# A change to a kernel

A Trainium2 kernel in Tile. Each change is traced through the code before it is run; then its result is given, and at the end why.

## The inputs

From the reference program:

~~~python
D_MODEL = 1024
BATCH = 1
SEQ = 256
DEPTH = 2
HEAD_DIM = 64
RWKV_HEADS = 8
RWKV_DIM = RWKV_HEADS * HEAD_DIM
DECAY_LORA = 64
ICLR_LORA = 64
GATE_LORA = 128
GA_Q_HEADS = 8
GA_KV_HEADS = 2
WA_Q_HEADS = 8
WA_KV_HEADS = 2
WINDOW = 128
BLOCK = 128
GRID_W = 64
ROPE_THETA = 10000.0
D_FF = 2816
N_BRANCH = 3
NORM_EPS = 1e-6
LNX_EPS = HEAD_DIM * 1e-5
NEG_INF = -1e30
RWKV_SPLITS = (RWKV_DIM, RWKV_DIM, RWKV_DIM, DECAY_LORA, DECAY_LORA, ICLR_LORA, ICLR_LORA, GATE_LORA)
RWKV_COLS = 3 * RWKV_DIM + 2 * DECAY_LORA + 2 * ICLR_LORA + GATE_LORA
GA_COLS = (GA_Q_HEADS + 2 * GA_KV_HEADS) * HEAD_DIM
WA_COLS = (WA_Q_HEADS + 2 * WA_KV_HEADS) * HEAD_DIM
GATE_COLS = N_BRANCH * D_MODEL
IN_COLS = RWKV_COLS + GA_COLS + WA_COLS + GATE_COLS
kernel_name = 'hybrid_rwkv7_axial_gqa_swa_macaron'
~~~

The reference program's inputs, by name, type and shape:

~~~text
x: float32 [1, 256, 1024]
ffn1_norm: float32 [2, 1024]
ffn1_w_up: float32 [2, 1024, 5632]
ffn1_w_down: float32 [2, 2816, 1024]
mix_norm: float32 [2, 1024]
w_in: float32 [2, 1024, 6528]
rwkv_mu: float32 [2, 1920]
rwkv_w0: float32 [2, 2, 512]
rwkv_w2: float32 [2, 2, 64, 512]
rwkv_a0: float32 [2, 2, 512]
rwkv_a2: float32 [2, 2, 64, 512]
rwkv_g2: float32 [2, 128, 512]
rwkv_k_k: float32 [2, 512]
rwkv_k_a: float32 [2, 512]
rwkv_r_k: float32 [2, 8, 64]
rwkv_lnx_g: float32 [2, 512]
rwkv_lnx_b: float32 [2, 512]
ga_q_norm: float32 [2, 64]
ga_k_norm: float32 [2, 64]
wa_sink: float32 [2, 8]
w_o_rwkv: float32 [2, 512, 1024]
w_o_ga: float32 [2, 512, 1024]
w_o_wa: float32 [2, 512, 1024]
w_out: float32 [2, 1024, 1024]
ffn2_norm: float32 [2, 1024]
ffn2_w_up: float32 [2, 1024, 5632]
ffn2_w_down: float32 [2, 2816, 1024]
final_norm: float32 [1024]
~~~

## The kernel

This version passes the check below. Parts that the changes do not touch are left out, as marked.

~~~python
from contextlib import ExitStack
import numpy as np
import concourse.bass as bass
import concourse.tile as tile
from concourse import mybir
F32 = mybir.dt.float32
F32R = mybir.dt.float32r
AF = mybir.ActivationFunctionType
ALU = mybir.AluOpType
AX = mybir.AxisListType
PSUM = bass.MemoryType.PSUM
D = 1024
S = 256
DFF = 2816
EPS = 1e-6
NRAW, NHI, NLO = 4, 4, 4
class Net:
    def __init__(self, ctx, tc, a, out):
        self.tc, self.nc, self.a, self.out = tc, tc.nc, a, out
        nc = tc.nc
        self.base = ctx.enter_context(tc.tile_pool(name="base", bufs=1))
        self.wp = ctx.enter_context(tc.tile_pool(name="wp", bufs=1))
        self.ps = ctx.enter_context(tc.tile_pool(name="ps", bufs=4, space=PSUM))
        b = self.base
        self.x = b.tile([128, 2, D], F32, name="x_res")
        self.hT = [b.tile([128, 8, S], F32R, name=f"hT{i}") for i in range(2)]
# ... lines 27 to 33 stand in the diff
            for j in range(2):
# ... lines 35 to 40 stand in the diff
        c = 0
        for s in srcs:
            shp = s.shape
            n = 1
            for d in shp[1:]:
                n *= d
            dst = raw[:, c:c + n]
            if len(shp) == 3:
                dst = dst.rearrange("p (k c) -> p k c", k=shp[1])
            nc.sync.dma_start(out=dst, in_=s)
            c += n
        hi = self.wp.tile([128, 1024], F32R, name="w_hi", tag="w_hi", bufs=NHI)
        lo = self.wp.tile([128, 1024], F32R, name="w_lo", tag="w_lo", bufs=NLO)
        nc.scalar.activation(hi[:, :c], raw[:, :c], AF.Copy)
# ... lines 55 to 61 stand in the diff
        mm(out, xh, wl, start=False, stop=False)
        mm(out, xl, wh, start=False, stop=stop)
    def acc(self, shape, name):
        return self.ps.tile(shape, F32, name=name, tag="acc", bufs=4)
    def bank(self, shape, name):
        return self.ps.tile(shape, F32, name=name, tag="aux", bufs=4)
    def split_T(self, src, n, dst, k0, ts, scale=1.0):
        nc = self.nc
        for j in range(0, n, 4):
# ... lines 71 to 77 stand in the diff
        nc = self.nc
        nc.scalar.activation(hi, pv, AF.Copy, scale=scale)
        if scale == 1.0:
            nc.vector.tensor_tensor(lo, pv, hi.bitcast(F32), ALU.subtract)
        else:
            nc.vector.scalar_tensor_tensor(lo, pv, scale, hi.bitcast(F32), ALU.mult, ALU.subtract)
    def gain(self, src, alloc):
        t = alloc()
        self.nc.sync.dma_start(out=t[:, 0:D], in_=src.unsqueeze(0).to_broadcast([128, D]))
        return t
    def normed(self, t, g):
        nc = self.nc
        h = g[:, D * (t + 1):D * (t + 2)]
        ss = self.wp.tile([128, 1], F32, name="ss", tag="ss", bufs=2)
        rs = self.wp.tile([128, 1], F32, name="rs", tag="rs", bufs=2)
        nc.scalar.activation(h, self.x[:, t, :], AF.Square, accum_out=ss)
        nc.gpsimd.tensor_scalar(ss, ss, 1.0 / D, EPS, ALU.mult, ALU.add)
# ... lines 95 to 97 left out
    def norm_T(self, t, g):
        self.split_T(self.normed(t, g), 8, self.hT, 0, slice(128 * t, 128 * t + 128))
    def store(self, t, g):
        self.nc.sync.dma_start(out=self.out[0, 128 * t:128 * t + 128, :], in_=self.normed(t, g))
    def follow(self, nxt, alloc):
        g = self.gain(nxt, alloc)
        last = len(nxt.shape) == 1 and nxt is self.a["final_norm"]
        return (lambda t: self.store(t, g)) if last else (lambda t: self.norm_T(t, g))
    def down(self, yT, w, nk, scale, then, tail=4):
        nc = self.nc
        acc = [[self.acc([128, 512], f"dn{t}{h}") for h in range(2)] for t in range(2)]
        held = []
        for k in range(nk):
            u = self.unit(w[128 * k:128 * k + 128, :])
            if k >= nk - tail:
                held.append((k, u))
                continue
            for t in range(2):
                for h in range(2):
                    self.mm3(acc[t][h], yT, k, slice(128 * t, 128 * t + 128), u, slice(512 * h, 512 * h + 512), k == 0, False)
        for t in range(2):
            for h in range(2):
                for k, u in held:
                    self.mm3(acc[t][h], yT, k, slice(128 * t, 128 * t + 128), u, slice(512 * h, 512 * h + 512), k == 0, k == nk - 1)
                xs = self.x[:, t, 512 * h:512 * h + 512]
                nc.vector.scalar_tensor_tensor(xs, acc[t][h], scale, xs, ALU.mult, ALU.add)
            then(t)
    def ffn(self, l, which, nxt, head=None, then=None):
        nc, a, tc = self.nc, self.a, self.tc
        wu, wd = a[f"{which}_w_up"][l], a[f"{which}_w_down"][l]
        with tc.tile_pool(name="ffn", bufs=1) as fp:
# ... lines 129 to 135 left out
            for g in range(6):
# ... lines 137 to 139 left out
                def one(kind, first):
                    res = [self.acc([128, 512], f"up{kind}{t}") for t in range(2)]
                    units = []
                    for kp in range(4):
                        rows = slice(256 * kp, 256 * kp + 256)
                        if kind < 2:
                            c0 = DFF * kind + 512 * g
                            u = self.unit(wu[rows, c0:c0 + 512].rearrange("(k p) c -> p k c", p=128))
                        else:
                            u = self.unit(*[wu[256 * kp + 128 * kk:256 * kp + 128 * kk + 128, :].rearrange("p (two c) -> p two c", two=2)[:, :, 2560:] for kk in range(2)])
                        units.append(u)
                        if not first:
                            for kk in range(2):
                                for t in range(2):
                                    k = 2 * kp + kk
                                    self.mm3(res[t], self.hT, k, slice(128 * t, 128 * t + 128), u, slice(512 * kk, 512 * kk + 512), k == 0, k == 7)
                    if first:
                        for t in range(2):
                            for k in range(8):
                                self.mm3(res[t], self.hT, k, slice(128 * t, 128 * t + 128), units[k // 2], slice(512 * (k % 2), 512 * (k % 2) + 512), k == 0, k == 7)
                    return res
                if g < 5:
                    gate = one(0, g == 0)
                    up = one(1, False)
                    gs, us = slice(0, 512), slice(0, 512)
                else:
                    gate = up = one(2, False)
                    gs, us = slice(0, 256), slice(256, 512)
                for t in range(2):
                    sg, av = sgv[0][(2 * g + t) % 3], sgv[1][(2 * g + t) % 3]
                    nc.scalar.activation(sg[:, :ng], gate[t][:, gs], AF.Silu)
# ... lines 171 to 176 stand in the diff
QKV0, GATE0 = 1920, 3456
def load_consts(n):
    nc, a, b = n.nc, n.a, n.base
    n.mask = b.tile([128, 128], F32, name="mask")
    n.eye2 = b.tile([128, 64], F32, name="eye2")
    n.bones = b.tile([128, 128], F32, name="bones")
    hl = b.tile([128, 4], F32, name="hsel")
    n.hsel, n.lane = hl[:, 0:2], hl[:, 2:4]
# ... lines 185 to 187 left out
class Mixer:
    def __init__(self, n, l, mp):
        self.n, self.l, self.mp, self.nc, self.a = n, l, mp, n.nc, n.a
        for x in ("w2", "a2", "g2", "par", "c1", "c2", "wa0h", "kah", "ka1"):
            setattr(self, x, getattr(n, x))
    def t(self, shape, name, tag=None, bufs=1, dt=F32):
        return self.mp.tile(shape, dt, name=name, tag=tag or name, bufs=bufs)
    @staticmethod
    def load_params(n, l):
        nc, a, b = n.nc, n.a, n.base
        if l == 0:
            n.w2, n.a2, n.g2 = (b.tile([128, 512], F32, name=x) for x in ("w2", "a2", "g2"))
            n.par = b.tile([128, R_N], F32, name="par")
# ... lines 201 to 203 left out
        prow = n.wp.tile([128, 1024], F32, name="prow", tag="w_raw", bufs=NRAW)[:R_N, :128]
        r = 0
        for nm, k in PARTS:
            src = a[nm][l]
            if len(src.shape) == 2:
                src = src.rearrange("h c -> (h c)")
            nc.scalar.dma_start(out=prow[r:r + k, :], in_=src.rearrange("(n p) -> n p", p=128))
            r += k
        nc.scalar.dma_start(out=n.w2, in_=a["rwkv_w2"][l].rearrange("d j c -> (d j) c"))
# ... lines 213 to 219 stand in the diff
        v(n.c1, par[:, 0:15], -1.0, 1.0, ALU.mult, ALU.add)
        v(n.c2, par[:, 0:15], 0.5, None, ALU.mult)
        v(n.wa0h, par[:, 15:31], 0.5, None, ALU.mult)
        v(n.kah, par[:, R_KA:R_KA + 4], 0.5, None, ALU.mult)
        v(n.ka1, par[:, R_KA:R_KA + 4], -0.5, 1.0, ALU.mult, ALU.add)
    def proj(self, c0, first=False, lo=None):
        n, w = self.n, self.a["w_in"][self.l]
        res = [n.acc([128, 512], f"pj{t}") for t in range(2)]
        units = []
        for kp in range(4):
            u = n.unit(w[256 * kp:256 * kp + 256, c0:c0 + 512].rearrange("(k p) c -> p k c", p=128), lo_engine=lo)
            units.append(u)
            if not first:
                for kk in range(2):
                    for t in range(2):
                        k = 2 * kp + kk
                        n.mm3(res[t], n.hT, k, slice(128 * t, 128 * t + 128), u, slice(512 * kk, 512 * kk + 512), k == 0, k == 7)
        if first:
            for t in range(2):
                for k in range(8):
                    n.mm3(res[t], n.hT, k, slice(128 * t, 128 * t + 128), units[k // 2], slice(512 * (k % 2), 512 * (k % 2) + 512), k == 0, k == 7)
        return res
    def qkv(self):
        nc = self.nc
        att = self.t([128, 16 * 256], "att", tag="Z")
        self.qk = att[:, 0:3072].rearrange("p (t c) -> p t c", t=2)
        split = self.t([128, 8 * 256], "qkT", tag="merged", dt=F32R)
        self.kT = split[:, 0:1024].rearrange("p (i k s) -> p i k s", i=2, k=2)
# ... lines 248 to 251 left out
        self.P = [at2[:, 1664 + 512 * i:2176 + 512 * i].rearrange("p (t s) -> p t s", t=2) for i in range(4)]
# ... lines 253 to 258 left out
        self.PT = [at3[:, 704 + 512 * i:1216 + 512 * i].rearrange("p (t s) -> p t s", t=2) for i in range(2)]
        self.sq = at3[:, 704:1344]
        self.rope.append(at3[:, 1728:1984].rearrange("p (i t c) -> p i t c", i=2, t=2))
# ... lines 262 to 277 left out
        for i in range(3):
            r = self.proj(QKV0 + 512 * i, first=(i == 0))
            for t in range(2):
                nc.scalar.activation(self.qk[:, t, 512 * i:512 * i + 512], r[t], AF.Copy)
    def attention(self, kind):
        nc, n = self.nc, self.n
        V = nc.vector
        o = 768 * kind
        qk = self.qk
        if kind == 0:
            ss = self.sm[:, 0:20].rearrange("p (t h) -> p t h", t=2)
            rs = self.sm[:, 20:40].rearrange("p (t h) -> p t h", t=2)
            for t in range(2):
                nc.scalar.activation(self.sq, qk[:, t, 0:640], AF.Square)
                V.tensor_reduce(ss[:, t], self.sq.rearrange("p (h c) -> p h c", c=64), AX.X, ALU.add)
            nc.gpsimd.tensor_scalar(self.sm[:, 0:20], self.sm[:, 0:20], 1.0 / 64, EPS, ALU.mult, ALU.add)
            nc.gpsimd.tensor_tensor(self.sm[:, 20:40], self.sm[:, 0:20], n.mhalf[:, 0:1].to_broadcast([128, 20]), ALU.pow)
        for t in range(2):
            x = qk[:, t, o:o + 640]
# ... lines 297 to 307 left out
            for h0, h1, C, Sn in secs:
                m = h1 - h0
                for r in range(nr):
                    for h in range(2):
                        dst = slice(32 * r + f * h, 32 * r + f * h + f)
                        src = slice(32 * r + f * (1 - h), 32 * r + f * (1 - h) + f)
                        V.tensor_tensor(t2h[:, h0:h1, dst], xh[:, h0:h1, src], Sn[:, dst].unsqueeze(1).to_broadcast([128, m, f]), ALU.mult)
            V.tensor_tensor(xh[:, 8:10, :], xh[:, 8:10, :], secs[-1][2].unsqueeze(1).to_broadcast([128, 2, 64]), ALU.mult)
            V.tensor_tensor(x[:, 512:640], x[:, 512:640], self.t2[:, 512:640], ALU.add)
            V.tensor_tensor(x[:, 0:512], t1, self.t2[:, 0:512], ALU.add)
            if kind == 0:
                V.tensor_tensor(xh, xh, rs[:, t].unsqueeze(2).to_broadcast([128, 10, 64]), ALU.mult)
# ... lines 320 to 326 stand in the diff
            nc.scalar.activation(self.kT[E[0], 0, kv, :], src, AF.Copy)
            nc.scalar.activation(self.kT[E[1], 0, kv, :], src, AF.Copy)
            for i in range(2):
                V.tensor_tensor(self.kT[E[i], 1, kv, :], src, self.kT[E[0], 0, kv, :].bitcast(F32), ALU.subtract)
        yT = [self.t([128, 4, S], f"yT{i}", tag=f"yT{i}", bufs=2, dt=F32R) for i in range(2)]
        self.yT[kind] = yT
        sm = self.sm
# ... lines 334 to 340 stand in the diff
                nc.scalar.activation(q[ep, e, :], p[ep, :256], AF.Copy)
                V.tensor_tensor(q[eo, e, :], p[ep, :256], q[ep, e, :].bitcast(F32), ALU.subtract)
        def soft(h):
            pr, e, kv = h // 2, h % 2, h // 4
            sc = n.bank([128, 2, 256], "sc")
# ... lines 346 to 352 stand in the diff
            c = 40 + 8 * (h % 4)
            mx, nm, den = sm[:, c:c + 2], sm[:, c + 2:c + 4], sm[:, c + 4:c + 6]
            V.tensor_reduce(mx, sc, AX.X, ALU.max)
            if kind == 1:
                V.scalar_tensor_tensor(nm, mx, 0.125, self.sink[:, h:h + 1].to_broadcast([128, 2]), ALU.mult, ALU.max)
# ... lines 358 to 360 left out
            P = self.P[h % 4]
            for t in range(2):
                nc.scalar.activation(P[:, t, :], sc[:, t, :], AF.Exp, scale=0.125, bias=nm[:, t:t + 1], accum_out=den[:, t:t + 1])
            if kind == 1:
                es = sm[:, c + 6:c + 8]
                nc.scalar.activation(es, nm, AF.Exp, bias=self.sink[:, h:h + 1])
                V.tensor_tensor(den, den, es, ALU.add)
            V.reciprocal(den, den)
            for t in range(2):
                V.tensor_scalar(P[:, t, :], P[:, t, :], den[:, t:t + 1], None, ALU.mult)
        def pv(pr):
            kv = pr // 2
            for e in range(2):
                P = self.P[(2 * pr + e) % 4]
# ... lines 375 to 386 stand in the diff
        soft(1)
        for pr in range(4):
            if pr < 3:
                qsplit(pr + 1)
                soft(2 * pr + 2)
                yield
                soft(2 * pr + 3)
            pv(pr)
            yield
    def rwkv_begin(self):
        nc, n, w = self.nc, self.n, self.a["w_in"][self.l]
        self.RKV = self.t([128, 3, 4, S], "RKV")
        self.LG = self.t([128, 3, S], "LG")
        scr = self.t([128, 520], "projpad", tag="gth", bufs=2)
        pad = [scr[:, 260 * i:260 * i + 258] for i in range(2)]
        scr2 = self.t([128, 512], "projsum", tag="kas", bufs=2)
# ... lines 403 to 407 left out
    def rwkv_proj(self, g):
        nc, n, w = self.nc, self.n, self.a["w_in"][self.l]
        if True:
            nch = 3 if g == 3 else 4
            wd = 128 * nch
            acc = [n.acc([128, 512], f"rk{j}") for j in range(nch)]
            units = []
            for kp in range(4):
                u = n.unit(w[256 * kp:256 * kp + 256, 512 * g:512 * g + wd].rearrange("(k p) c -> p k c", p=128))
                units.append(u)
            for kp in range(4):
                for j in range(nch):
# ... lines 420 to 426 stand in the diff
                        mm(o, wl, n.hT[0][:, k, :], start=False, stop=(k == 7))
            for j in range(nch):
                ch = 4 * g + j
                dst = self.LG[:, j, :] if g == 3 else self.RKV[:, g, j, :]
                i = self.npad = self.npad + 1
                p = self.pads[i % 2]
                nc.scalar.activation(p[:, 1:257], acc[j][:, :S], AF.Copy)
                nc.scalar.activation(dst, acc[j][:, :S], AF.Copy, scale=self.c1[:, ch:ch + 1])
                tt = self.shts[i % 2]
                nc.gpsimd.tensor_tensor(tt, p[:, 0:256], p[:, 2:258], ALU.add)
                nc.vector.scalar_tensor_tensor(dst, tt, self.c2[:, ch:ch + 1], dst, ALU.mult, ALU.add)
    def lora_act(self):
        nc = self.nc
        nc.scalar.activation(self.LG[:, 0, :], self.LG[:, 0, :], AF.Tanh)
        nc.scalar.activation(self.LG[:, 2, :], self.LG[:, 2, :], AF.Tanh, scale=0.5)
        nc.vector.tensor_scalar(self.LG[:, 2, :], self.LG[:, 2, :], 0.5, 0.5, ALU.mult, ALU.add)
    def head_rsqrt(self, sq, npair, mul, add, floor, nm):
        nc, n = self.nc, self.n
        sp = n.bank([128, 512], "hs")
# ... lines 446 to 452 stand in the diff
        rb = nm.rearrange("p (h c) -> p h c", c=64)
        nc.scalar.activation(rb, ss[:, :2 * W].unsqueeze(2).to_broadcast([128, 2 * W, 64]), AF.Copy)
        banks = []
        for p0 in range(0, npair, 2):
# ... lines 457 to 463 stand in the diff
        nc = self.nc
        self.kkh = self.t([128, 4, S], "kkh")
        scr = self.t([128, 2048], "kkscr", tag="bk8")
        sq = scr[:, 0:1024].rearrange("p (a s) -> p a s", a=4)
        for p in range(4):
            nc.scalar.activation(self.kkh[:, p, :], self.RKV[:, 1, p, :], AF.Copy, scale=self.par[:, R_KK + p:R_KK + p + 1])
        nc.scalar.activation(sq, self.kkh, AF.Square)
        banks = self.head_rsqrt(sq, 4, 1.0, 1e-24, True, scr[:, 1024:2048])
# ... lines 472 to 474 left out
    def prep(self, hf):
        nc, n = self.nc, self.n
        V = nc.vector
        ps = slice(2 * hf, 2 * hf + 2)
        r, k = (self.RKV[:, i, ps, :] for i in range(2))
        for d in range(2):
            def R(x):
                return (x if d == 0 else x[:, :, ::-1]).rearrange("p a (c t) -> p a c t", c=4)
            ds = slice(64 * d, 64 * d + 64)
            wp, ap = n.bank([128, 2, S], "lw"), n.bank([128, 2, S], "la")
            sw = self.t([128, 2, 4, 65], "sw")
            th = self.t([128, 2, S], "tha")
            nc.gpsimd.memset(sw[:, :, :, 0:1], 0.0)
# ... lines 488 to 495 stand in the diff
            V.tensor_scalar(sw[:, :, :, 1:65], sw[:, :, :, 1:65], 1.0, None, ALU.add)
            flat = sw.rearrange("p a c t -> p (a c t)")
            cs = flat
            V.tensor_tensor_scan(cs, n.scanm, flat, 0.0, ALU.mult, ALU.add)
            E1 = self.t([128, 2, 4, 65], "E1")
            Wi = self.t([128, 2, 4, 64], "Wi")
            nc.scalar.activation(E1.rearrange("p a c t -> p (a c t)"), cs, AF.Exp, scale=-0.5 * KAP)
            nc.scalar.activation(Wi, cs.rearrange("p (a c t) -> p a c t", a=2, c=4)[:, :, :, 1:65], AF.Exp, scale=0.5 * KAP)
            yield
            if d == 0:
                kk = self.kkh[:, ps, :]
                self.BK = self.t([128, 16, 2, 64], "BK", tag="bk8")
                self.ARV = self.t([128, 16, 3, 64], "ARV")
                self.kas = self.t([128, 2, S], "kas", bufs=2)
                self.Wc = self.t([128, 2, 2, 4], "Wc", bufs=2)
            nc.gpsimd.tensor_copy(self.Wc[:, d], E1[:, :, :, 64])
            gs = slice(8 * d, 8 * d + 8)
            g4 = lambda x: x.rearrange("p (a c) t -> p a c t", a=2)
            V.tensor_tensor(g4(self.ARV[:, gs, 0, :]), R(r), E1[:, :, :, 1:65], ALU.mult)
            for e in range(2):
                eh = slice(64 * e, 64 * e + 64)
                V.scalar_tensor_tensor(g4(self.ARV[eh, gs, 1 + e, :]), R(kk)[eh], -2.0, E1[eh, :, :, 0:64], ALU.mult, ALU.mult)
            kd = self.t([128, 2, S], "kd")
            for pp in range(2):
                p = 2 * hf + pp
                V.tensor_scalar(kd[:, pp, :], th[:, pp, :], self.kah[:, p:p + 1], self.ka1[:, p:p + 1], ALU.mult, ALU.add)
            if d == 0:
                nc.gpsimd.tensor_copy(self.kas, kd)
            else:
                nc.gpsimd.tensor_tensor(self.kas, self.kas, kd[:, :, ::-1], ALU.add)
            kd4 = kd.rearrange("p a (c t) -> p a c t", c=4)
            th4 = th.rearrange("p a (c t) -> p a c t", c=4)
            V.tensor_tensor(kd4, R(k), kd4, ALU.mult)
            V.scalar_tensor_tensor(th4, th4, 1.0, Wi, ALU.add, ALU.mult)
            for e in range(2):
                eh = slice(64 * e, 64 * e + 64)
                V.tensor_tensor(g4(self.BK[eh, gs, e, :]), R(kk)[eh], th4[eh], ALU.mult)
                nc.gpsimd.tensor_tensor(g4(self.BK[eh, gs, 1 - e, :]), kd4[eh], Wi[eh], ALU.mult)
            yield
    def prep_v(self, hf):
        nc = self.nc
        v = self.RKV[:, 2, 2 * hf:2 * hf + 2, :]
        for d in range(2):
            x = (v if d == 0 else v[:, :, ::-1]).rearrange("p a (c t) -> p a c t", c=4)
            gs = slice(8 * d, 8 * d + 8)
            for e in range(2):
                eh = slice(64 * e, 64 * e + 64)
# ... lines 543 to 549 stand in the diff
        Z = self.t([128, 2, 16, 128], "Zt", tag="Z")
        E = [slice(0, 64), slice(64, 128)]
        for q in range(4):
            for e in range(2):
                b = n.bank([128, 4, 128], "Lp")
                for c in range(4):
                    g = 4 * q + c
                    mm(b[:, c, :], BK[E[e], g].rearrange("p a t -> p (a t)"), ARV[E[e], g, 0:2 + e:1 + e, :], start=True, stop=True)
# ... lines 558 to 574 stand in the diff
        for e in range(2):
            for b in range(2):
                p0 = 64 * e + 32 * b
                V.transpose(sol[p0:p0 + 32], LA[p0:p0 + 32, e, :, 32 * b:32 * b + 32].rearrange("p g (u t) -> p t u g", u=2))
        Df = scr[:, 512:768]
        Dm = Df.rearrange("p (t s) -> p t s", t=16)
        V.scalar_tensor_tensor(Dm, sol[:, :, 0:16], n.lane[:, 0:1], sol[:, :, 16:32], ALU.mult, ALU.add)
        stmp = scr[:, 768:832]
        for s in range(1, 15):
            m = 15 - s
# ... lines 585 to 591 stand in the diff
        TD = blk(2).rearrange("p (g t) -> p g t", g=16)
        V.transpose(TD.rearrange("p g (u t) -> p t u g", u=2), sol)
        Tn = self.t([128, 16, 32], "Tn", tag="kd")
        V.transpose(Tn, TD)
        Q = [(e, b, slice(64 * e + 32 * b, 64 * e + 32 * b + 32)) for b in range(2) for e in range(2)]
        Gt = blk(0).rearrange("p (g t) -> p g t", g=16)
        gp = n.bank([128, 16, 32], "gp")
        for g in range(16):
# ... lines 600 to 605 stand in the diff
                mm(tp[p, g, :], Gt[p, g, :], TD[p, g, :], start=True, stop=True)
        T2 = blk(3).rearrange("p (g t) -> p g t", g=16)
        V.scalar_tensor_tensor(T2, TD, 2.0, tp, ALU.mult, ALU.add)
        Tn = self.t([128, 16, 32], "Tn", tag="kd")
        V.transpose(Tn, T2)
# ... lines 611 to 616 stand in the diff
            for e in range(2):
# ... lines 618 to 630 stand in the diff
                for e in range(2):
# ... lines 632 to 637 stand in the diff
                for e in range(2):
                    mm(b[E[e], c, :], TT[E[e], 4 * q + c, :], Z[E[e], e, 4 * q + c, :], start=True, stop=True)
# ... lines 640 to 645 stand in the diff
                for e in range(2):
                    mm(b[E[e], c, :], Z[E[e], e, 4 * q + c, 64:128], LR[E[e], e, 4 * q + c, :], start=True, stop=True)
# ... lines 648 to 654 stand in the diff
            for e in range(2):
                for q in range(4):
                    g = 4 * q + c
                    mm(b[E[e], q, :], LR[:, e, g, 64:128], Z[:, e, g, 0:64], start=True, stop=(c == 0))
                    if c:
                        mm(b[E[e], q, :], ARV[E[e], g, 1, :], Ss[c][E[e], q, :], start=False, stop=True)
# ... lines 661 to 666 stand in the diff
            for e in range(2):
                for c in range(4):
                    for pp in range(2):
                        q = 2 * d + pp
                        g = 4 * q + c
                        o = b[E[e], pp, c, :]
                        mm(o, Z[:, e, g, 0:64], LR[:, e, g, 0:64], start=True, stop=(c == 0))
# ... lines 674 to 697 stand in the diff
            V.tensor_scalar(y[:, pp, :], y[:, pp, :], self.par[:, R_LG + p:R_LG + p + 1], self.par[:, R_LB + p:R_LB + p + 1], ALU.mult, ALU.add)
            V.scalar_tensor_tensor(bon[:, pp, :], r[:, pp, :], self.par[:, R_RK + p:R_RK + p + 1], k[:, pp, :], ALU.mult, ALU.mult)
        nc.gpsimd.tensor_tensor(bon, bon, kas, ALU.mult)
        bb = n.bank([128, 2, S], "bonp")
        gb = n.bank([128, 2, S], "gatep")
        for pp in range(2):
# ... lines 704 to 741 stand in the diff
        self.rwkv_begin()
        A, B, P = self.attention(0), self.attention(1), self.prep(0)
        self.rwkv_proj(3)
        go(A)
        self.lora_act()
        go(P)
        go(A, 1)
        self.rwkv_proj(1)
        go(A, 2)
        self.kk_norm()
        self.rwkv_proj(0)
        go(A, 2)
        go(B)
        go(P, 2)
        go(A, 9)
        self.rwkv_proj(2)
        go(B, 3)
        go(P)
        go(B, 9)
        go(P, 9)
# ... lines 762 to 781 stand in the diff
def consts():
    c = {}
    f = np.float32
    c["c_ident"] = np.eye(128, dtype=f)
    s, t = np.meshgrid(np.arange(64), np.arange(64), indexing="ij")
# ... lines 787 to 793 left out
    sc = np.ones((8, 65), f)
    sc[:, 0] = 0.0
    c["c_scan"] = np.tile(sc.reshape(1, 520), (128, 1))
    tok = np.arange(S)
    def tab(pos, dim):
        inv = (f(10000.0) ** (-np.arange(0, dim, 2, dtype=f) / f(dim))).astype(f)
        ang = pos.astype(f)[:, None] * inv[None, :]
        cs, sn = np.cos(ang).astype(f), np.sin(ang).astype(f)
        return np.concatenate([cs, cs], 1), np.concatenate([-sn, sn], 1)
# ... lines 803 to 810 left out
def network(tc, a, out):
    with ExitStack() as ctx:
# ... lines 813 to 815 left out
        for l in range(2):
            n.ffn(l, "ffn1", a["mix_norm"][l], head=a["ffn1_norm"][0] if l == 0 else None, then=lambda: Mixer.load_params(n, l))
            with tc.tile_pool(name="mix", bufs=1) as mp:
                Mixer(n, l, mp).run(a["ffn2_norm"][l])
            n.ffn(l, "ffn2", a["ffn1_norm"][1] if l == 0 else a["final_norm"])
_INS = ["x", "ffn1_norm", "ffn1_w_up", "ffn1_w_down", "mix_norm", "w_in", "rwkv_mu", "rwkv_w0", "rwkv_w2",
        "rwkv_a0", "rwkv_a2", "rwkv_g2", "rwkv_k_k", "rwkv_k_a", "rwkv_r_k", "rwkv_lnx_g", "rwkv_lnx_b",
        "ga_q_norm", "ga_k_norm", "wa_sink", "w_o_rwkv", "w_o_ga", "w_o_wa", "w_out",
        "ffn2_norm", "ffn2_w_up", "ffn2_w_down", "final_norm"]
def kernel(**inputs):
    import concourse.bacc as bacc
    from concourse.bass_utils import run_bass_kernel_spmd
# ... lines 828 to 839 left out
~~~

## The check

Each version is built for the chip and then run in the instruction-level simulator with its race detector on. The run must end, and the outputs must be finite and agree with the reference within bounds. A version can fail by a data race, a semaphore race, a deadlock, NaN or inf, wrong values, a read of memory that it has not written, or a refusal by the build. The simulator fills memory that was never written with NaN and refuses most reads of bytes that still belong to an earlier tile. Tile gives a tile its slot at its first write; tiles of one tag take their slots in the order in which the code first writes them, while other ready work may be reordered; a deadlock over slots is found when the kernel is built.

## Change 1, to the kernel above

~~~diff
--- before.py
+++ after.py
@@ -27,7 +27,7 @@
         self.ident = b.tile([128, 128], F32, name="ident")
         self.mhalf = b.tile([128, 16], F32, name="mhalf")
         nc.gpsimd.memset(self.mhalf, -0.5)
-        self.first = True
+        self.pin = False
     def load_x(self):
         nc, a = self.nc, self.a
         for t in range(2):
@@ -35,6 +35,14 @@
                 nc.sync.dma_start(out=self.x[:, t, 512 * j:512 * j + 512],
                                   in_=a["x"][0, 128 * t:128 * t + 128, 512 * j:512 * j + 512])
         nc.sync.dma_start(out=self.ident, in_=a["c_ident"])
+    def mm(self, *a, **k):
+        return self.kept(self.nc.tensor.matmul(*a, **k))
+    def tr(self, *a, **k):
+        return self.kept(self.nc.tensor.transpose(*a, **k))
+    def kept(self, i):
+        if self.pin:
+            self.tc.keep_in_program_order(i)
+        return i
     def unit(self, *srcs, lo_engine=None):
         nc = self.nc
         raw = self.wp.tile([128, 1024], F32, name="w_raw", tag="w_raw", bufs=NRAW)
@@ -55,7 +63,7 @@
         (lo_engine or nc.vector).tensor_tensor(lo[:, :c], raw[:, :c], hi[:, :c].bitcast(F32), ALU.subtract)
         return hi, lo
     def mm3(self, out, xT, k, ts, wu, ws, start, stop):
-        mm = self.nc.tensor.matmul
+        mm = self.mm
         xh, xl = xT[0][:, k, ts], xT[1][:, k, ts]
         wh, wl = wu[0][:, ws], wu[1][:, ws]
         mm(out, xh, wh, start=start, stop=False)
@@ -71,7 +79,7 @@
             m = min(4, n - j)
             p = self.bank([128, 512], "tp")
             for i in range(m):
-                nc.tensor.transpose(p[:, 128 * i:128 * i + 128], src[:, 128 * (j + i):128 * (j + i) + 128], self.ident)
+                self.tr(p[:, 128 * i:128 * i + 128], src[:, 128 * (j + i):128 * (j + i) + 128], self.ident)
             pv = p[:, :128 * m].rearrange("p (k t) -> p k t", k=m)
             self.split(pv, dst[0][:, k0 + j:k0 + j + m, ts], dst[1][:, k0 + j:k0 + j + m, ts], scale)
     def split(self, pv, hi, lo, scale=1.0):
@@ -171,6 +179,9 @@
                     nc.vector.tensor_tensor(av[:, :ng], sg[:, :ng], up[t][:, us], ALU.mult)
                     self.split_T(av, ng // 128, aT, 4 * g, slice(128 * t, 128 * t + 128))
             self.down(aT, wd, 22, 0.5, self.follow(nxt, alloc))
+LOPAT = [0]
+CAP = 32
+FILL = {'L0': 0.5, 'L1': 0.5, 'T0': 0.5, 'T1': 0.5, 'inv0': 3, 'inv1': 3, 'g10': 1, 'g11': 1, 'g20': 1, 'g21': 1, 'g30': 0.5, 'g31': 0.5, 'tt0': 0.5, 'tt1': 0.5, 'lv0': 0.5, 'lv1': 0.5, 'tx0': 0.5, 'tx1': 0.5, 'rm0': 0.5, 'rm1': 0.5, 'st0': 0.5, 'st1': 0.5, 'pr0': 1, 'pv0': 1, 'p1_0': 1, 'p2_0': 1, 'p3_0': 1}
 KAP = float(np.exp(-0.5))
 R_MU, R_W0, R_A0, R_KK, R_KA, R_RK, R_LG, R_LB, R_N = 0, 15, 23, 31, 35, 39, 43, 47, 51
 PARTS = [("rwkv_mu", 15), ("rwkv_w0", 8), ("rwkv_a0", 8), ("rwkv_k_k", 4), ("rwkv_k_a", 4), ("rwkv_r_k", 4), ("rwkv_lnx_g", 4), ("rwkv_lnx_b", 4)]
@@ -213,7 +224,7 @@
         nc.scalar.dma_start(out=n.a2, in_=a["rwkv_a2"][l].rearrange("d j c -> (d j) c"))
         nc.scalar.dma_start(out=n.g2, in_=a["rwkv_g2"][l])
         pp = n.bank([128, 512], "parp")
-        nc.tensor.transpose(pp[:, :R_N], prow, n.ident[:R_N, :R_N])
+        n.tr(pp[:, :R_N], prow, n.ident[:R_N, :R_N])
         par = n.par
         nc.vector.tensor_copy(par, pp[:, :R_N])
         v = nc.gpsimd.tensor_scalar
@@ -320,7 +331,7 @@
         yield
         p = n.bank([128, 512], "kTp")
         for t in range(2):
-            nc.tensor.transpose(p[:, 128 * t:128 * t + 128], qk[:, t, o + 512:o + 640], n.ident)
+            n.tr(p[:, 128 * t:128 * t + 128], qk[:, t, o + 512:o + 640], n.ident)
         for kv in range(2):
             E = [slice(64 * kv, 64 * kv + 64), slice(64 - 64 * kv, 128 - 64 * kv)]
             src = p[E[0], :256]
@@ -334,7 +345,7 @@
         def qsplit(pr):
             p = n.bank([128, 512], "qTp")
             for t in range(2):
-                nc.tensor.transpose(p[:, 128 * t:128 * t + 128], qk[:, t, o + 128 * pr:o + 128 * pr + 128], n.ident)
+                n.tr(p[:, 128 * t:128 * t + 128], qk[:, t, o + 128 * pr:o + 128 * pr + 128], n.ident)
             q = self.qT[pr % 2]
             for e in range(2):
                 ep, eo = slice(64 * e, 64 * e + 64), slice(64 - 64 * e, 128 - 64 * e)
@@ -346,7 +357,7 @@
             q = self.qT[pr % 2]
             for t in range(2):
                 for i in range(2):
-                    nc.tensor.matmul(sc[:, t, :], q[:, e, 128 * t:128 * t + 128], self.kT[:, i, kv, :], start=(i == 0), stop=(i == 1))
+                    n.mm(sc[:, t, :], q[:, e, 128 * t:128 * t + 128], self.kT[:, i, kv, :], start=(i == 0), stop=(i == 1))
             if kind == 1:
                 mid = sc.rearrange("p t s -> p (t s)")[:, 128:384]
                 V.tensor_tensor(mid, mid, self.wam, ALU.add)
@@ -375,12 +386,12 @@
                 pt = n.bank([128, 2, 256], "ptp")
                 for t in range(2):
                     for kt in range(2):
-                        nc.tensor.transpose(pt[:, kt, 128 * t:128 * t + 128], P[:, t, 128 * kt:128 * kt + 128], n.ident)
+                        n.tr(pt[:, kt, 128 * t:128 * t + 128], P[:, t, 128 * kt:128 * kt + 128], n.ident)
                 nc.scalar.activation(self.PT[e], pt, AF.Copy)
             yp = n.bank([128, 512], "yp")
             for kt in range(2):
                 for e in range(2):
-                    nc.tensor.matmul(yp[64 * e:64 * e + 64, :256], qk[:, kt, o + 640 + 64 * kv:o + 704 + 64 * kv], self.PT[e][:, kt, :], start=(kt == 0), stop=(kt == 1))
+                    n.mm(yp[64 * e:64 * e + 64, :256], qk[:, kt, o + 640 + 64 * kv:o + 704 + 64 * kv], self.PT[e][:, kt, :], start=(kt == 0), stop=(kt == 1))
             n.split(yp[:, :256], yT[0][:, pr, :], yT[1][:, pr, :])
         qsplit(0)
         soft(0)
@@ -420,7 +431,7 @@
                     for kk in range(2):
                         k = 2 * kp + kk
                         wh, wl = (x[:, wd * kk + 128 * j:wd * kk + 128 * j + 128] for x in units[kp])
-                        mm = nc.tensor.matmul
+                        mm = n.mm
                         o = acc[j][:, :S]
                         mm(o, wh, n.hT[0][:, k, :], start=(k == 0), stop=False)
                         mm(o, wh, n.hT[1][:, k, :], start=False, stop=False)
@@ -446,7 +457,7 @@
         W = 2 * npair
         for t in range(2):
             for p in range(npair):
-                nc.tensor.matmul(sp[:, W * t + 2 * p:W * t + 2 * p + 2], sq[:, p, 128 * t:128 * t + 128], n.hsel, start=True, stop=True)
+                n.mm(sp[:, W * t + 2 * p:W * t + 2 * p + 2], sq[:, p, 128 * t:128 * t + 128], n.hsel, start=True, stop=True)
         ss = self.t([128, 16], "hss", bufs=2)
         nc.vector.tensor_scalar(ss[:, :2 * W], sp[:, :2 * W], mul, add, ALU.mult, ALU.max if floor else ALU.add)
         nc.gpsimd.tensor_tensor(ss[:, :2 * W], ss[:, :2 * W], n.mhalf[:, :2 * W], ALU.pow)
@@ -457,7 +468,7 @@
             b = n.bank([128, 2, S], "hb")
             for p in range(2):
                 for t in range(2):
-                    nc.tensor.transpose(b[:, p, 128 * t:128 * t + 128], rb[:, W * t + 2 * (p0 + p):W * t + 2 * (p0 + p) + 2, :].rearrange("p e c -> p (e c)"), n.ident)
+                    n.tr(b[:, p, 128 * t:128 * t + 128], rb[:, W * t + 2 * (p0 + p):W * t + 2 * (p0 + p) + 2, :].rearrange("p e c -> p (e c)"), n.ident)
             banks.append(b)
         return banks
     def kk_norm(self):
@@ -488,8 +499,8 @@
             for pp in range(2):
                 p = 2 * hf + pp
                 cs = slice(128 * p, 128 * p + 128)
-                nc.tensor.matmul(wp[:, pp, :], self.w2[ds, cs], self.LG[ds, 0, :], start=True, stop=True)
-                nc.tensor.matmul(ap[:, pp, :], self.a2[ds, cs], self.LG[ds, 1, :], start=True, stop=True)
+                n.mm(wp[:, pp, :], self.w2[ds, cs], self.LG[ds, 0, :], start=True, stop=True)
+                n.mm(ap[:, pp, :], self.a2[ds, cs], self.LG[ds, 1, :], start=True, stop=True)
                 rv = (lambda x: x) if d == 0 else (lambda x: x[:, ::-1])
                 nc.scalar.activation(sw[:, pp, :, 1:65], rv(wp[:, pp, :]).rearrange("p (c t) -> p c t", c=4), AF.Tanh, scale=0.5, bias=self.wa0h[:, 4 * d + p:4 * d + p + 1])
                 nc.scalar.activation(th[:, pp, :], rv(ap[:, pp, :]), AF.Tanh, scale=0.5, bias=self.wa0h[:, 8 + 4 * d + p:8 + 4 * d + p + 1])
@@ -543,7 +554,7 @@
                 nc.scalar.activation(self.ARV[eh, gs, 2 - e, :].rearrange("p (a c) t -> p a c t", a=2), x[eh], AF.Copy)
     def wkv(self, hf):
         nc, n = self.nc, self.n
-        V, mm = nc.vector, nc.tensor.matmul
+        V, mm = nc.vector, n.mm
         BK, ARV = self.BK, self.ARV
         LA = self.t([128, 2, 16, 64], "LAt", tag="LA")
         LR = self.t([128, 2, 16, 128], "LRt", tag="LR")
@@ -558,17 +569,18 @@
                 gs = slice(4 * q, 4 * q + 4)
                 V.tensor_tensor(LA[:, e, gs, :], b[:, :, 64:128], n.mask[:, 64:128].unsqueeze(1).to_broadcast([128, 4, 64]), ALU.mult)
                 V.tensor_tensor(LR[:, e, gs, 0:64], b[:, :, 0:64], n.mask[:, 0:64].unsqueeze(1).to_broadcast([128, 4, 64]), ALU.mult)
+            yield "L"
         for e in range(2):
             for i in range(2):
                 gs = slice(8 * i, 8 * i + 8)
                 b1, b2 = n.bank([128, 8, 64], "T1"), n.bank([128, 8, 64], "T2")
                 for g in range(8):
                     idn = n.ident[E[e], E[e]]
-                    nc.tensor.transpose(b1[:, g, :], BK[E[e], 8 * i + g].rearrange("p a t -> p (a t)"), idn)
-                    nc.tensor.transpose(b2[:, g, :], ARV[E[e], 8 * i + g, 1:3, :].rearrange("p a t -> p (a t)"), idn)
+                    n.tr(b1[:, g, :], BK[E[e], 8 * i + g].rearrange("p a t -> p (a t)"), idn)
+                    n.tr(b2[:, g, :], ARV[E[e], 8 * i + g, 1:3, :].rearrange("p a t -> p (a t)"), idn)
                 nc.scalar.activation(LR[:, e, gs, 64:128], b1, AF.Copy)
                 nc.scalar.activation(Z[:, e, gs, 0:64], b2, AF.Copy)
-        yield
+            yield "T"
         scr = self.t([128, 2048], "sol", tag="bk8")
         blk = lambda i: scr[:, 512 * i:512 * i + 512]
         sol = blk(0).rearrange("p (t s) -> p t s", t=16)
@@ -585,7 +597,7 @@
             tv = stmp[:, :m * s].rearrange("p (t c) -> p t c", t=m)
             V.tensor_tensor(tv, Dm[:, s + 1:16, s:s + 1].to_broadcast([128, m, s]), Dm[:, s:s + 1, 0:s].to_broadcast([128, m, s]), ALU.mult)
             V.tensor_tensor(Dm[:, s + 1:16, 0:s], Dm[:, s + 1:16, 0:s], tv, ALU.add)
-        yield
+        yield "inv"
         V.memset(Df[:, 0:256:17], 1.0)
         V.tensor_scalar(sol[:, :, 0:16], Dm, n.lane[:, 0:1], None, ALU.mult)
         V.tensor_scalar(sol[:, :, 16:32], Dm, n.lane[:, 1:2], None, ALU.mult)
@@ -600,6 +612,7 @@
             for e, b, p in Q:
                 mm(gp[p, g, :], LA[p, e, g, 32 * b:32 * b + 32], Tn[p, g, :], start=True, stop=True)
         V.tensor_tensor(Gt, gp, Tn, ALU.subtract)
+        yield "g1"
         tp = n.bank([128, 16, 32], "tp1")
         for g in range(16):
             for e, b, p in Q:
@@ -611,6 +624,7 @@
         TT = self.TT
         for e, b, p in Q:
             nc.scalar.activation(TT[p, :, 32 * b:32 * b + 32], T2[p], AF.Copy)
+        yield "g2"
         Gt = Tn
         gp = n.bank([128, 16, 32], "gp")
         for g in range(16):
@@ -618,13 +632,14 @@
                 mm(gp[64 * e + 32:64 * e + 64, g, :], LA[64 * e:64 * e + 32, e, g, 32:64], Tn[64 * e:64 * e + 32, g, :], start=True, stop=True)
         for e in range(2):
             nc.scalar.activation(Gt[64 * e + 32:64 * e + 64], gp[64 * e + 32:64 * e + 64], AF.Copy)
+        yield "g3"
         tp = n.bank([128, 16, 32], "tp2")
         for g in range(16):
             for e in range(2):
                 mm(tp[64 * e:64 * e + 32, g, :], Gt[64 * e + 32:64 * e + 64, g, :], T2[64 * e + 32:64 * e + 64, g, :], start=True, stop=True)
         for e in range(2):
             V.tensor_copy(TT[64 * e:64 * e + 32, :, 32:64], tp[64 * e:64 * e + 32])
-        yield
+        yield "tt"
         for i in range(2):
             b = n.bank([128, 8, 64], "lv")
             for g in range(8):
@@ -632,6 +647,7 @@
                     mm(b[E[e], g, :], LA[E[1 - e], e, 8 * i + g, :], Z[E[1 - e], e, 8 * i + g, 0:64], start=True, stop=True)
             for e in range(2):
                 (V.tensor_copy if e else nc.scalar.copy)(Z[E[e], e, 8 * i:8 * i + 8, 64:128], b[E[e]])
+        yield "lv"
         for q in range(4):
             b = n.bank([128, 4, 128], "tx")
             for c in range(4):
@@ -640,6 +656,7 @@
             for e in range(2):
                 dst = Z[E[e], e, 4 * q:4 * q + 4, :].rearrange("p c (h t) -> p c h t", h=2)[:, :, ::-1, :]
                 (V.tensor_copy if e else nc.scalar.copy)(dst, b[E[e]].rearrange("p c (h t) -> p c h t", h=2))
+            yield "tx"
         for q in range(4):
             b = n.bank([128, 4, 128], "rm")
             for c in range(4):
@@ -648,7 +665,7 @@
             gs = slice(4 * q, 4 * q + 4)
             V.tensor_tensor(ARV[:, gs, 0, :], ARV[:, gs, 0, :], b[:, :, 0:64], ALU.add)
             V.tensor_tensor(ARV[:, gs, 1, :], b[:, :, 64:128], n.eye2.unsqueeze(1).to_broadcast([128, 4, 64]), ALU.add)
-        yield
+            yield "rm"
         Ss = [None]
         for c in range(3):
             b = n.bank([128, 4, 64], "st")
@@ -661,6 +678,7 @@
             s = LA[:, 0, 4 * c:4 * c + 4, :]
             V.tensor_tensor(s, b[:, :, :], self.Wc.rearrange("p d a c -> p (d a) c")[:, :, c:c + 1].to_broadcast([128, 4, 64]), ALU.mult)
             Ss.append(s)
+            yield "st"
         yb = []
         for d in range(2):
             b = n.bank([128, 2, 4, 64], "y")
@@ -674,24 +692,27 @@
                         if c:
                             mm(o, Ss[c][E[e], q, :], ARV[E[e], g, 0, :], start=False, stop=True)
             yb.append(b.rearrange("p a c t -> p a (c t)"))
+            yield "y"
         self.pz = self.t([128, 4, 512], "pz", tag="Z")
         y = self.pz[:, 0].rearrange("p (a s) -> p a s", a=2)
         nc.scalar.activation(y, yb[1][:, :, ::-1], AF.Copy)
         V.tensor_tensor(y, y, yb[0], ALU.add)
         self.y = y
         yield
-    def post(self, hf, y, kas, yT):
+    def post(self, hf, y, kas, yT, fill):
         nc, n = self.nc, self.n
-        V, mm = nc.vector, nc.tensor.matmul
+        V, mm = nc.vector, n.mm
         ps = slice(2 * hf, 2 * hf + 2)
         r, k, v = (self.RKV[:, i, ps, :] for i in range(3))
         b = n.bank([128, 2, S], "mean")
         for pp in range(2):
             mm(b[:, pp, :], n.bones, y[:, pp, :], start=True, stop=True)
+        fill("p1")
         V.tensor_tensor(y, y, b, ALU.subtract)
         sq, bon = (self.pz[:, i].rearrange("p (a s) -> p a s", a=2) for i in (1, 2))
         nc.scalar.activation(sq, y, AF.Square)
         rb = self.head_rsqrt(sq, 2, 1.0 / 64, 64 * 1e-5, False, self.pz[:, 3])[0]
+        fill("p2")
         V.tensor_tensor(y, y, rb, ALU.mult)
         for pp in range(2):
             p = 2 * hf + pp
@@ -704,38 +725,56 @@
             p = 2 * hf + pp
             mm(bb[:, pp, :], n.bones, bon[:, pp, :], start=True, stop=True)
             mm(gb[:, pp, :], self.g2[:, 128 * p:128 * p + 128], self.LG[:, 2, :], start=True, stop=True)
+        fill("p3")
         V.scalar_tensor_tensor(bon, bb, 64.0, v, ALU.mult, ALU.mult)
         V.tensor_tensor(y, y, bon, ALU.add)
         V.tensor_tensor(y, y, gb, ALU.mult)
         n.split(y, yT[0][:, ps, :], yT[1][:, ps, :])
-    def branch(self, j, yT, wo, last=False):
+    def branch(self, j, yT, wo):
         nc, n = self.nc, self.n
-        w = self.a[wo][self.l]
+        w, wi = self.a[wo][self.l], self.a["w_in"][self.l]
         for h in range(2):
-            gt = self.proj(GATE0 + 1024 * j + 512 * h, lo=nc.gpsimd)
-            th = []
-            for t in range(2):
-                x = self.t([128, 520], "gth", bufs=2)[:, :512]
-                nc.scalar.activation(x, gt[t], AF.Tanh, scale=0.5)
-                th.append(x)
+            c0 = GATE0 + 1024 * j + 512 * h
+            gt = [n.acc([128, 512], f"gt{t}") for t in range(2)]
+            for kp in range(4):
+                u = n.unit(wi[256 * kp:256 * kp + 256, c0:c0 + 512].rearrange("(k p) c -> p k c", p=128), lo_engine=self.lo())
+                for kk in range(2):
+                    k = 2 * kp + kk
+                    for t in range(2):
+                        n.mm3(gt[t], n.hT, k, slice(128 * t, 128 * t + 128), u, slice(512 * kk, 512 * kk + 512), k == 0, k == 7)
+                if kp == 3:
+                    th = []
+                    for t in range(2):
+                        x = self.t([128, 520], "gth", bufs=2)[:, :512]
+                        nc.scalar.activation(x, gt[t], AF.Tanh, scale=0.5)
+                        th.append(x)
+                yield
             cs = slice(512 * h, 512 * h + 512)
-            units = [n.unit(w[256 * kp:256 * kp + 256, cs].rearrange("(k p) c -> p k c", p=128), lo_engine=nc.gpsimd) for kp in range(2)]
-            for t in range(2):
-                r = n.acc([128, 512], "wo")
-                for k in range(4):
-                    n.mm3(r, yT, k, slice(128 * t, 128 * t + 128), units[k // 2], slice(512 * (k % 2), 512 * (k % 2) + 512), k == 0, k == 3)
-                m = self.merged[:, t, cs]
-                if j == 1:
-                    nc.vector.scalar_tensor_tensor(m, th[t], 1.0, r, ALU.add, ALU.mult)
-                else:
-                    nc.vector.scalar_tensor_tensor(th[t], th[t], 1.0, r, ALU.add, ALU.mult)
-                    nc.gpsimd.tensor_tensor(m, m, th[t], ALU.add)
+            r = [n.acc([128, 512], f"wo{t}") for t in range(2)]
+            for kp in range(2):
+                u = n.unit(w[256 * kp:256 * kp + 256, cs].rearrange("(k p) c -> p k c", p=128), lo_engine=self.lo())
+                for t in range(2):
+                    for kk in range(2):
+                        k = 2 * kp + kk
+                        n.mm3(r[t], yT(), k, slice(128 * t, 128 * t + 128), u, slice(512 * kk, 512 * kk + 512), k == 0, k == 3)
+                    if kp == 1:
+                        m = self.merged[:, t, cs]
+                        if j == 1:
+                            nc.vector.scalar_tensor_tensor(m, th[t], 1.0, r[t], ALU.add, ALU.mult)
+                        else:
+                            nc.vector.scalar_tensor_tensor(th[t], th[t], 1.0, r[t], ALU.add, ALU.mult)
+                            nc.gpsimd.tensor_tensor(m, m, th[t], ALU.add)
+                yield
+    def lo(self):
+        self.nlo += 1
+        return self.nc.vector if LOPAT[self.nlo % len(LOPAT)] else self.nc.gpsimd
     def run(self, nxt):
         n, nc = self.n, self.nc
         self.yT = {}
         def go(g, k=1):
             for _ in range(k):
                 next(g, None)
+        n.pin = True
         self.qkv()
         self.TT = self.t([128, 16, 64], "TT")
         nc.gpsimd.memset(self.TT, 0.0)
@@ -762,20 +801,38 @@
         self.prep_v(0)
         self.merged = self.t([128, 2, D], "merged")
         ya = [self.t([128, 4, S], f"yT{i}", tag=f"yT{i}", bufs=2, dt=F32R) for i in range(2)]
-        W, P = self.wkv(0), self.prep(1)
-        go(W, 2)
-        go(P)
-        go(W, 9)
-        y0, kas0 = self.y, self.kas
-        go(P, 9)
-        self.prep_v(1)
-        self.post(0, y0, kas0, ya)
-        go(self.wkv(1), 9)
-        self.post(1, self.y, self.kas, ya)
         yb, yc = self.yT[0], self.yT[1]
-        self.branch(1, yb, "w_o_ga")
-        self.branch(2, yc, "w_o_wa")
-        self.branch(0, ya, "w_o_rwkv")
+        self.nlo = 0
+        def fillers():
+            for j, yT, wo in ((1, lambda: yb, "w_o_ga"), (2, lambda: yc, "w_o_wa"), (0, lambda: ya, "w_o_rwkv")):
+                yield from self.branch(j, yT, wo)
+        F = fillers()
+        state = [0.0, 0]
+        def fill(step, cap=CAP):
+            state[0] += FILL.get(step, 0.0)
+            while state[0] >= 1.0:
+                state[0] -= 1.0
+                if state[1] < cap:
+                    state[1] += 1
+                    next(F, None)
+        for hf in range(2):
+            W = self.wkv(hf)
+            if hf == 0:
+                P = self.prep(1)
+            for step in W:
+                if step == "inv" and hf == 0:
+                    go(P)
+                fill(f"{step}{hf}")
+            y, kas = self.y, self.kas
+            if hf == 0:
+                for _ in P:
+                    fill("pr0")
+                self.prep_v(1)
+                fill("pv0")
+            self.post(hf, y, kas, ya, lambda k: fill(f"{k}_{hf}"))
+        for _ in F:
+            pass
+        n.pin = False
         for t in range(2):
             n.split_T(self.merged[:, t, :], 8, n.hT, 0, slice(128 * t, 128 * t + 128), 0.5)
         n.down(n.hT, self.a["w_out"][self.l], 8, 1.0, n.follow(nxt, lambda: self.t([128, 3 * D], "gh", tag="Z")))
~~~

### Trace

1. The diff, hunk by hunk.
 - `self.first` goes and `self.pin = False` comes. `mm`, `tr` and `kept` wrap TensorE calls and, while pinned, call `keep_in_program_order`.
 - `mm3`, `split_T`, `load_params`, `attention`, `rwkv_proj`, `head_rsqrt`, `prep`, `wkv` and `post` use these wrappers; operands are unchanged.
 - `LOPAT`, `CAP = 32` and `FILL` are new constants.
 - `wkv` gets named yields, more of them than before.
 - `post` takes `fill` and calls it at three points.
 - `branch` becomes a generator: PSUM tag "acc" (gt0, gt1, wo0, wo1), tag "gth", units in w_raw/w_hi/w_lo, and `yT()` called late.
 - `lo()` picks the engine of the subtraction.
 - `run` drives `wkv`, `prep(1)`, `post` and the fillers together, then drains the fillers and clears `pin`.

2. Wrappers. `mm` passes its arguments to `nc.tensor.matmul` and returns the instruction; `tr` does the same for transpose. Shapes, banks and start flags stay as they were. The builder method is not printed; only its name tells what it does. Nothing more can be drawn from these hunks.

3. `lo()`. `LOPAT = [0]` has length 1, so `self.nlo % 1` is 0 and the pick is always `nc.gpsimd`. The operands are raw, hi and lo tiles of `wp`, all in SBUF, so the PSUM ban on GpSimd in the Trainium skill's PSUM page is not touched. `self.nlo = 0` is set before the first `next(F)`.

4. Do the fillers run out of "acc" slots? There are 4 slots. One pass of `h` allocates gt0, gt1, then wo0, wo1. The gt pair is last read by the Tanh activations at `kp == 3`, before the wo pair is used; the wo pair is last read by the `scalar_tensor_tensor` in the sixth piece. The next gt pair can therefore follow. Everything in `wkv` and `post` uses "aux", a separate tag. The "gth" tag has 2 slots: the two tanh tiles are consumed at `kp == 1` of the same `h`, before the next pair. This closes.

5. "aux" slots, 4. At "inv" in half 0, `go(P)` takes lw and la; the Tp and Lp banks were already evacuated in code order. In `post`, bb and gb stay live across `fill("p3")`, but fillers take no "aux" bank. In `wkv` the two y banks live until `self.pz` is written. No count exceeds 4.

6. Tags "bk8", "Z" and "merged". "sol" replaces BK after the L and T steps read it. At "inv" the first segment of `prep(1)` runs, up to the yield before `self.BK = ...`; the later segments run after `W` ends. So the half-0 BK and ARV are not replaced early. `y, kas = self.y, self.kas` is captured before the rest of `P` runs, and `kas` has 2 slots. `self.merged` is first written by filler piece 6, after attention has been driven past the kT reads. These close.

7. The filler count, by hand. Each `branch` yields 4 gate pieces and 2 output pieces per `h`, 12 in all. Order of branches is 1, 2, 0. Hence pieces 1–12 read yb, 13–24 read yc, and 25–36 belong to branch 0 with `lambda: ya`. In branch 0, pieces 25–28 are gates at h=0, piece 29 is `kp = 0` (k = 0, 1 of ya), piece 30 is `kp = 1` (k = 2, 3 of ya).

8. Credits in half 0. L: 4 × 0.5 = 2. T: the yield sits in the `e` loop, 2 × 0.5 = 1. inv: 3. g1: 1. g2: 1. g3, tt, lv: 0.5 each, 1.5. tx: 4 × 0.5 = 2. rm: 2. st: 3 × 0.5 = 1.5. "y" and the bare yield have no key and give 0. The sum is 15. `prep` yields twice per `d`, 4 in all; one goes at "inv", so `for _ in P` gives 3 × "pr0" = 3. "pv0" gives 1, and p1_0, p2_0, p3_0 give 3. Total before half 1: 22 pieces. All halves are exact in floating point.

9. Is yb still being read when ya takes its slot? Tags "yT0" and "yT1" have 2 slots and three tiles each: kind 0, kind 1, ya. ya is first written by `n.split(y, yT[0][:, ps, :], ...)` in `post(0)`, at which point 22 pieces have been issued, so branch 1 with all its yb reads has ended. The slot comes free without a cycle.

10. Credits in half 1, starting at 22. L brings 24, T brings 25, inv brings 28, g1 brings 29, g2 brings 30. The cap does not hold this back: `if state[1] < cap` with `cap = 32` allows pieces up to 32. Piece 29 at g1 reads ya k = 0, 1, which `post(0)` wrote with `ps = slice(0, 2)`. Piece 30 at g2 reads ya k = 2, 3.

11. Who writes ya[:, 2:4, :] before piece 30? Only `self.post(1, ...)` with `ps = slice(2, 4)`, and it is called after the `for step in W` loop of half 1 ends. Piece 30 runs inside that loop. Both operands of `mm3`, `yT[0][:, k, ts]` and `yT[1][:, k, ts]` for k = 2 and 3, are therefore read with no earlier write under that tile. Late binding through `yT()` does not help, since ya is never rebound. Tracked dependencies can only make the later write wait for this read.

12. What do those bytes hold? The slot belonged to yb, whose four chunks `attention(0)` wrote whole. ya is placed there, and only chunks 0 and 1 have been rewritten. Chunks 2 and 3 still carry the earlier tile's bytes, and the simulator refuses a read of them. Pinning TensorE order keeps piece 30 ahead of the `post(1)` matmuls, so no schedule mends the order.

13. The remaining pieces. After 32, the cap stops the fillers and pieces 33–36 run after `post(1)`; these would be sound. The final `split_T` reads merged after all branches.

14. Weighing. Slots, banks and engines close; the certain fault, present already in layer 0, is the read of ya chunks 2 and 3 at step g2 of half 1. It would give wrong numbers if it went through, but the refused read comes first. The forecast is a read of bytes that still hold another tile's data.

Verdict before the run: it reads memory that it has not written, or goes out of bounds (chance of passing: 4 in 100).

### Result

The version read memory that it had not written, or went out of bounds.

~~~text
RuntimeError: Attempt to read data for sbuf tensor yT0_2944 (id: 361) accessed memory that's potentially conflicting with
  - yT0_1975 (line 205, 
~~~

## Trying a fix

Steps 10 to 12 found it. Tile yT0_2944, read in the message, is ya; yT0_1975, likely yb, still owns the bytes of chunks 2 and 3. The message is cut after line 205. `CAP = 32` admits piece 30 before `post(1)`; the cap must end at 29.

~~~diff
--- before.py
+++ after.py
@@ -181,5 +181,5 @@
             self.down(aT, wd, 22, 0.5, self.follow(nxt, alloc))
 LOPAT = [0]
-CAP = 32
+CAP = 29
 FILL = {'L0': 0.5, 'L1': 0.5, 'T0': 0.5, 'T1': 0.5, 'inv0': 3, 'inv1': 3, 'g10': 1, 'g11': 1, 'g20': 1, 'g21': 1, 'g30': 0.5, 'g31': 0.5, 'tt0': 0.5, 'tt1': 0.5, 'lv0': 0.5, 'lv1': 0.5, 'tx0': 0.5, 'tx1': 0.5, 'rm0': 0.5, 'rm1': 0.5, 'st0': 0.5, 'st1': 0.5, 'pr0': 1, 'pv0': 1, 'p1_0': 1, 'p2_0': 1, 'p3_0': 1}
 KAP = float(np.exp(-0.5))
~~~

With 29, the last piece issued inside the loops reads only ya chunks 0 and 1, which `post(0)` wrote. Pieces 30 to 36 are drained after `post(1)`, when all four chunks exist. The new risk is that gt and wo accumulators and the two "gth" tiles stay live across `post(1)`, but that step uses only "aux" banks. A second fault in the pinned order could still have been hidden, a small weight. Chance of passing: 90 in 100.

The patched version passed the check.

The run confirms that holding back pieces 30 to 32 is enough; the patched version was not run on a chip. It cures the order and gives up only those three pieces' overlap with the half-1 `wkv`. "must end at 29" is too strict: a lower cap also keeps piece 30 back. The forecast's "gt and wo accumulators" is wrong for gt: piece 28's Tanh has already read that pair, so wo0, wo1 and the "gth" tiles stay live.

## Why change 1 failed

The rule that decides the case comes from the check: most reads of bytes that still belong to an earlier tile are refused, this matmul's among them. The late `yT()` fetches a tile, not a promise that its chunks are filled.

Before the change, `self.branch(0, ya, "w_o_rwkv")` stood after both `post` calls, so both halves of ya were written first.

By the code, a chip would multiply stale attention values into the output (not run).

The trace in hindsight. The forecast was right; steps 10 and 11 decided it, and their counts hold when recounted. Step 5 is false in a name: "the Tp and Lp banks"; the banks before "inv" are "Lp", "T1" and "T2". The finding does not rest on it. Step 7 is too wide where it has pieces 1–12 read yb and 13–24 read yc: only the four output pieces of each branch do, and the gate pieces read `n.hT`; its numbering holds. Step 12 rested partly on a builder method that is not printed, `keep_in_program_order`; the read before its write in code order suffices without it. The patched version still issues piece 29 at g1 of half 1, so its passing supports step 10's reading that chunks 0 and 1 are ready there. That `yT0_1975` is yb stays likely, since the message is cut.

To carry over. When work is moved into a generator that is advanced by credits under a cap, count the credits to the piece that first reads each chunk and check that the chunk's writer is issued before it.
